# A change to a kernel

A Trainium2 kernel in raw Bass. Each change is traced through the code before it is run; then its result is given, and at the end why.

## The inputs

From the reference program:

~~~python
D_MODEL = 2048
BATCH = 1
SEQ = 256
DEPTH = 2
N_MIXERS = 2
N_S5 = (DEPTH + 1) // 2
N_DSA = DEPTH // 2
S5_GROUP = 16
S5_GROUPS = D_MODEL // S5_GROUP
S5_STATE = 64
DT_MIN = 0.001
DT_MAX = 0.1
N_HEADS = 16
HEAD_DIM = D_MODEL // N_HEADS
IDX_HEADS = 16
IDX_DIM = 64
TOPK_MAX = 256
Q_BLOCK = 128
ROPE_THETA = 10000.0
DSA_IN = 3 * D_MODEL + IDX_HEADS * IDX_DIM + IDX_HEADS + IDX_DIM
D_FF = ((8 * D_MODEL // 3 + 255) // 256) * 256
ALPHA = (2.0 * DEPTH) ** 0.25
BETA = (8.0 * DEPTH) ** -0.25
LN_EPS = 1e-5
kernel_name = "hybrid_s5_dsa_deepnorm_adaln"
_drawn_inputs = setup_inputs
def setup_inputs(seed: int = 0) -> dict:
    key = jax.random.key(seed)
    ks = jax.random.split(key, 24)
    f32 = jnp.float32
    D = D_MODEL
    def nrm(k, shape, scale):
        return jax.random.normal(k, shape, f32) * scale
    x = nrm(ks[0], (BATCH, SEQ, D), 1.0)
    c = nrm(ks[1], (BATCH, D), 1.0)
    positions = (jax.random.randint(ks[2], (BATCH, 1), 0, 4096) + jnp.arange(SEQ)[None, :]).astype(jnp.int32)
    ada_w = nrm(ks[3], (DEPTH, D, 6 * D), 0.1 * D ** -0.5)
    ada_b = nrm(ks[4], (DEPTH, 6 * D), 0.01)
    ln_g = 1.0 + nrm(ks[5], (DEPTH, 2, D), 0.02)
    ln_b = nrm(ks[6], (DEPTH, 2, D), 0.02)
    s5_in_w = nrm(ks[7], (N_S5, D, D), D ** -0.5)
    n_idx = jnp.arange(S5_STATE, dtype=f32)
    s5_a_re = -0.5 * jnp.exp(nrm(ks[8], (N_S5, S5_GROUPS, S5_STATE), 0.05))
    s5_a_im = math.pi * n_idx + nrm(ks[9], (N_S5, S5_GROUPS, S5_STATE), 0.05)
    s5_log_dt = jax.random.uniform(ks[10], (N_S5, S5_GROUPS), f32, math.log(DT_MIN), math.log(DT_MAX))
    s5_b_re = nrm(ks[11], (N_S5, S5_GROUPS, S5_STATE, S5_GROUP), (2 * S5_GROUP) ** -0.5)
    s5_b_im = nrm(ks[12], (N_S5, S5_GROUPS, S5_STATE, S5_GROUP), (2 * S5_GROUP) ** -0.5)
    s5_c_re = nrm(ks[13], (N_S5, S5_GROUPS, S5_GROUP, S5_STATE), S5_STATE ** -0.5)
    s5_c_im = nrm(ks[14], (N_S5, S5_GROUPS, S5_GROUP, S5_STATE), S5_STATE ** -0.5)
    s5_d = nrm(ks[15], (N_S5, D), 1.0)
    s5_glu_w = nrm(ks[16], (N_S5, D, 2 * D), D ** -0.5)
    s5_glu_w = s5_glu_w.at[:, :, :D].multiply(BETA)
    s5_glu_b = nrm(ks[17], (N_S5, 2 * D), 0.01)
    dsa_in_w = nrm(ks[18], (N_DSA, D, DSA_IN), D ** -0.5)
    dsa_out_w = nrm(ks[19], (N_DSA, D, D), BETA * D ** -0.5)
    ffn_w_in = nrm(ks[20], (DEPTH, D, 2 * D_FF), D ** -0.5)
    ffn_w_out = nrm(ks[21], (DEPTH, D_FF, D), BETA * D_FF ** -0.5)
    return {"x": x, "c": c, "positions": positions, "ada_w": ada_w, "ada_b": ada_b,
            "ln_g": ln_g, "ln_b": ln_b, "s5_in_w": s5_in_w, "s5_a_re": s5_a_re, "s5_a_im": s5_a_im,
            "s5_log_dt": s5_log_dt, "s5_b_re": s5_b_re, "s5_b_im": s5_b_im, "s5_c_re": s5_c_re,
            "s5_c_im": s5_c_im, "s5_d": s5_d, "s5_glu_w": s5_glu_w, "s5_glu_b": s5_glu_b,
            "dsa_in_w": dsa_in_w, "dsa_out_w": dsa_out_w, "ffn_w_in": ffn_w_in, "ffn_w_out": ffn_w_out}
def setup_inputs(seed=0):
    import zlib
    import numpy as np
    out = dict(_drawn_inputs(seed))
    spreads = {}
    factors = {'ada_b': 4.95,
     's5_a_re': 64.0,
     's5_a_im': 36.584,
     's5_log_dt': 37.856,
     's5_b_re': 48.496,
     's5_b_im': 51.208,
     's5_c_re': 49.584,
     's5_c_im': 49.576,
     's5_glu_b': 8.0}
    for name, (base, spread) in spreads.items():
        noise = np.random.default_rng([zlib.crc32(name.encode()), seed]).standard_normal(out[name].shape)
        drawn = base * np.exp(spread * noise) if base else spread * noise
        out[name] = __import__('jax').numpy.asarray(drawn.astype(out[name].dtype))
    for name, factor in factors.items():
        out[name] = (out[name] * factor).astype(out[name].dtype)
    return out
~~~

## The kernel

This version passes the check below. Parts that the changes do not touch are left out, as marked.

~~~python
from contextlib import ExitStack
import numpy as np
import concourse.bass as bass
from concourse import mybir
F32 = mybir.dt.float32
F32R = mybir.dt.float32r
I32 = mybir.dt.int32
ALU = mybir.AluOpType
ACT = mybir.ActivationFunctionType
AXX = mybir.AxisListType.X
ds = bass.ds
P = 128
SEQ = 256
TOK = SEQ // P
D = 2048
KT = D // P
# ... lines 17 to 24 left out
GSIZE = 16
STATE = 64
# ... lines 27 to 29 left out
NB = 512
# ... lines 31 to 33 left out
RING = 4
# ... lines 35 to 53 left out
PAIRS = GROUPS // 2
# ... lines 55 to 74 left out
def build(nc, x, c, positions, ada_w, ada_b, ln_g, ln_b, s5_in_w, s5_a_re, s5_a_im, s5_log_dt, s5_b_re, s5_b_im,
          s5_c_re, s5_c_im, s5_d, s5_glu_w, s5_glu_b, dsa_in_w, dsa_out_w, ffn_w_in, ffn_w_out, consts, out):
    ctx = ExitStack()
    with ctx:
        K = 1024
# ... lines 80 to 92 left out
        ctx.enter_context(nc.sbuf_tensor("slab", [P, top[0] // 4], F32))
# ... lines 94 to 127 left out
        ident = at("ident", "ident", [P, P])
# ... lines 129 to 146 left out
        Btab = [[at(f"B{d}_{ri}_tab", w, [P, KT, P], plus=ri * 8 * K) for ri in range(2)] for d, w in ((0, "aT_hi"), (1, "aT_lo"))]
# ... lines 148 to 154 left out
        Bnat = [at("Bnat_re", "w_hi", [P, STATE, GSIZE]), at("Bnat_im", "w_hi", [P, STATE, GSIZE], plus=4 * K)]
# ... lines 156 to 160 left out
        BLdiag = [at("BLdiag_re", "w_lo", [P, PAIRS, 2, GSIZE]), at("BLdiag_im", "w_lo", [P, PAIRS, 2, GSIZE], plus=8 * K)]
# ... lines 162 to 171 left out
        parn = pre("parn", [P, P])
        cdn = pre("cdn", [2 * KT, P])
        biasn = pre("biasn", [P, P])
        pos_i = pre("pos_i", [P, TOK], I32)
# ... lines 176 to 178 left out
        a_im = pre("a_im", [P, STATE])
        ldt = pre("ldt", [P, 1])
# ... lines 181 to 213 left out
        PS = [ctx.enter_context(nc.psum_tensor("psA", [P, TOK, NB], F32)),
              ctx.enter_context(nc.psum_tensor("psB", [P, TOK, NB], F32))]
        T = ctx.enter_context(nc.psum_tensor("psT", [P, 2, NB], F32))
        M = ctx.enter_context(nc.psum_tensor("psM", [P, 2, NB], F32))
        keys = M[:, 0, SEQ:2 * SEQ].rearrange("p (t c) -> p t c", t=TOK)
        def sem(name):
            return ctx.enter_context(nc.semaphore(name))
        w_landed = [sem(f"w_landed{n}") for n in range(RING)]
        w_hi_ready, w_lo_ready, w_used = sem("w_hi_ready"), sem("w_lo_ready"), sem("w_used")
        raw_landed = [sem(f"raw_landed{n}") for n in range(KT // UK)]
        ada_landed = [sem(f"ada_landed{n}") for n in range(ARING)]
        acc_split = sem("acc_split")
        ada_used, brow_landed, chunk_summed, chunk_stored = (sem("ada_used"), sem("brow_landed"), sem("chunk_summed"),
                                                          sem("chunk_stored"))
        col_landed = [sem(f"col_landed{n}") for n in range(CRING + 4)]
        rows_read, rows_turned, cols_added = sem("rows_read"), sem("rows_turned"), sem("cols_added")
        col_used, bias_landed, bias_ready = sem("col_used"), sem("bias_landed"), sem("bias_ready")
        ps_free = [sem("psA_free"), sem("psB_free")]
        T_full, T_hi, T_free = sem("T_full"), sem("T_hi"), sem("T_free")
        rope_ready, rows_landed, row_used = sem("rope_ready"), [sem("rows_landed0"), sem("rows_landed1")], sem("row_used")
        glub_landed, sigmoid_done = sem("glub_landed"), sem("sigmoid_done")
        xn_ready, scale_ready, h_hi, h_ready = sem("xn_ready"), sem("scale_ready"), sem("h_hi"), sem("h_ready")
        var_ready, std_ready = sem("var_ready"), sem("std_ready")
        gained, half_full, last_landed = sem("gained"), sem("half_full"), sem("last_landed")
        dve = sem("dve")
# ... lines 239 to 244 stand in the diff
        bdiag_ready, b_turned, b_stored = sem("bdiag_ready"), sem("b_turned"), sem("b_stored")
        scaled_ready, scaled_turned, scaled_stored = sem("scaled_ready"), sem("scaled_turned"), sem("scaled_stored")
        imag_turned, imag_stored = sem("imag_turned"), sem("imag_stored")
        pair_full, pair_masked, c_scaled = sem("pair_full"), sem("pair_masked"), sem("c_scaled")
        part_free, part_added = [sem("part_free0"), sem("part_free1")], sem("part_added")
        bu_full, bu_read_act, bu_read_dve = sem("bu_full"), sem("bu_read_act"), sem("bu_read_dve")
        rec, y_full, gelu_done, g_hi, s5_done = (
            sem("rec"), sem("y_full"), sem("gelu_done"), sem("g_hi"), sem("s5_done"))
        diag_ready, x_scaled = sem("diag_ready"), sem("x_scaled")
        gbias_landed, gate_ready, gate_full, gate_done = sem("gbias_landed"), sem("gate_ready"), sem("gate_full"), sem("gate_done")
        idx_full, idx_relu, idx_read = sem("idx_full"), sem("idx_relu"), sem("idx_read")
        key_raw, key_turned = sem("key_raw"), sem("key_turned")
        lg_read = sem("lg_read")
        lg_full, lg_ready, exp_done, p_ready, pT_full, pT_ready, o_full, o_hi, o_ready = (
            sem("lg_full"), sem("lg_ready"), sem("exp_done"), sem("p_ready"), sem("pT_full"), sem("pT_ready"),
            sem("o_full"), sem("o_hi"), sem("o_ready"))
        out_ready, out_landed = sem("out_ready"), sem("out_landed")
        class Run:
            def __init__(self, kind, n, w, col, row=0, units=KT // UK, layer=0, part=0, ada=(), dense=None, before=None):
                self.kind, self.n, self.w, self.row, self.units = kind, n, w, row, units
# ... lines 265 to 269 left out
                self.per = self.blocks * units
# ... lines 271 to 275 left out
        for layer in range(DEPTH):
            if layer == 1:
                runs += [Run("rope", 4, dsa_in_w[0], (0, NB), layer=1, dense=(22, 3, 4, 19), before="ln"),
                         Run("idx", 1, dsa_in_w[0], (3 * D, 3 * D + NB), layer=1, ada=[(0, 1, 25)]),
                         Run("ki", 1, dsa_in_w[0], (3 * D + IDX_HEADS * IDX_DIM, 0), units=KT // KEY_K, layer=1),
# ... lines 281 to 318 left out
        AHEAD = RING - 1
# ... lines 320 to 323 left out
        def rounded(u):
            return u + 1 if u < glu.unit else u + 1 - glu.units
        def split(r, i, s):
            return (s == 1 and i == r.n - 1 and splits_last(r)) or (s == 0 and i == 0 and r.before == "ln")
        def next_of(r):
            return None if r is runs[-1] else runs[runs.index(r) + 1]
        slots, tenants, held = [], [], [-1] * (2 * RING)
        for r in runs:
            for i in range(r.n):
                for n in range(r.per):
                    if whole(r, i, n // r.units):
                        slots.append(None)
                        tenants.append(None)
                        continue
                    slot = min(range(2 * RING if split(r, i, n // r.units) else RING), key=lambda k: (held[k], -k))
                    slots.append(slot)
                    tenants.append(held[slot])
                    held[slot] = len(slots) - 1
        def high(u):
            return w_hi[:, slots[u]] if slots[u] < RING else w_hi_more[:, slots[u] - RING]
        def low(u):
            return w_lo[:, slots[u]] if slots[u] < RING else w_lo_more[:, slots[u] - RING]
# ... lines 346 to 416 left out
        def input_bank(n, g):
            if n > 4:
                q = 4 * (n - 4) + g
                return (PS[0], PS[1], T)[q // 2 % 3][:, q % 2]
            return PS[g // 2][:, g % 2] if n % 2 or n == 4 else (T, M)[g // 2][:, g % 2]
        def gate_bank(j):
            return M[:, 0] if j % 2 else PS[0][:, 1]
# ... lines 424 to 428 left out
        def states_of(n, g):
            bank = input_bank(n, g).rearrange("p (f r c) -> p c r f", f=2, r=2)
            half, f = divmod(2 * n, 8)
            return st[:, :, half, g, :, f:f + 2], bank
# ... lines 433 to 444 left out
        def product(r, i, s):
            if r is s5_in:
                return placed.index((i, r.units - 1, s)) + 1
            return r.unit + i * r.per + (s + 1) * r.units
        def cols(i, s):
            return slice(i * (2 * NB) + s * NB, i * (2 * NB) + s * NB + NB)
        block = ctx.enter_context(nc.Block())
# ... lines 452 to 469 stand in the diff
                ring = 6 if q < EARLY else ARING
                if u == 4:
                    sp.wait_ge(h_ready, s5_in.h0 + 4)
                if u >= ring:
                    sp.wait_ge(ada_used, u - ring + 1)
                sp.dma_start(ada_tile(q, k),
                             ada_w[layer, k * P:(k + 1) * P, c0 + (q - chunk0) * AW:c0 + (q - chunk0 + 1) * AW]
                             ).then_inc(ada_landed[k % ARING], 16)
            def col_unit(a):
                v, k, half = col_place(a)
                c0 = (D, 0, 2 * D, 4 * D, 3 * D)[v] + half * CW
                if col_tenant(a) >= 0:
                    sp.wait_ge(col_used, col_tenant(a) + 1)
                elif col_slot(a)[0] == CRING:
                    sp.wait_ge(pair_full, 4)
                    sp.wait_ge(scaled_ready, 2)
                sp.dma_start(col_tile(a), ada_w[0, k * P:(k + 1) * P, c0:c0 + CW]).then_inc(col_landed[col_slot(a)[0]], 16)
            def w_unit(r, i, n):
                slot = (r.unit + i * r.per + n) % RING
                s, k = divmod(n, r.units)
# ... lines 490 to 492 left out
                if r is key_run:
                    row = r.row + k * KEY_K * P
                    sp.dma_start(key_tile(w_raw[:, slot]),
                                 r.w[row:row + KEY_K * P, col:col + KEY_W].rearrange("(k p) n -> p k n", p=P)
                                 ).then_inc(w_landed[slot], 16)
                    return
                row = r.row + k * UK * P
                sp.dma_start(w_raw[:, slot], r.w[row:row + UK * P, col:col + NB].rearrange("(k p) n -> p k n", p=P)
                             ).then_inc(w_landed[slot], 16)
            def raw_unit(k):
                row, col = k * UK * P, glu.col[0]
                sp.dma_start(glu_raw[k][:], glu.w[row:row + UK * P, col:col + NB].rearrange("(k p) n -> p k n", p=P)
                             ).then_inc(raw_landed[k], 16)
# ... lines 506 to 513 stand in the diff
                    for ri, src in ((0, s5_c_re), (1, s5_c_im)):
                        sp.dma_start(Cnat[ri][:], src[0].rearrange("(t g) q n -> (g q) t n", g=8)).then_inc(cm_landed, 16)
            x_chunk(0)
            for n in range(len(placed)):
                if n < RING:
                    sp.wait_ge(col_used, CRING + n + 1)
                else:
                    sp.wait_ge(w_lo_ready, n - RING + 1)
# ... lines 522 to 526 left out
                if n >= 2:
                    for q_, k in ada_units(s5_in, 0, n - 2):
                        if q_ + k == 0:
                            sp.wait_ge(col_used, FRONT)
                        ada_unit(q_, k)
            for r in runs:
                if r is glu:
                    for a in range(FRONT, COLS):
                        m = a - FRONT
                        if m < RING:
                            sp.wait_ge(w_lo_ready, glu.unit - RING + m + 1)
                        elif m == RING:
                            sp.wait_ge(ada_used, EARLY * AU)
                        elif m == 6:
                            sp.wait_ge(T_full, s5_in.turn + 3)
                        col_unit(a)
                    sp.wait_ge(bu_full, 8)
                for i in range(r.n if r is not s5_in else 0):
                    q = chunk_of(r, i)
                    for n in range(r.per):
                        u = r.unit + i * r.per + n
                        if whole(r, i, n // r.units):
                            raw_unit(n)
                        elif r is glu and i == 0 and n < r.units + RING:
                            sp.wait_ge(col_used, glu_after(n - r.units))
                        else:
                            sp.wait_ge(w_lo_ready, rounded(u - RING))
                        if not whole(r, i, n // r.units):
                            w_unit(r, i, n)
                        if r.dense and i * r.per + n >= 2:
                            for q_, k in ada_units(r, 0, i * r.per + n - 2):
                                if r is glu and (q_, k) == (EARLY, 0):
                                    sp.wait_ge(y_full, len(PIECES))
                                if r.before == "ln" and (q_, k) == (r.dense[0], 0):
                                    sp.wait_ge(w_used, product(r, 0, 0))
                                ada_unit(q_, k)
                        if q is not None:
                            if i == 1 and n == 0 and r.before == "ln":
                                sp.wait_ge(w_used, product(r, 0, 0))
# ... lines 566 to 568 left out
            for n in range(4 * TOK):
                t, chunk = divmod(n, 4)
                sp.wait_ge(out_ready, n + 1)
                sp.dma_start(out.rearrange("b (a p) d -> p (b a) d", p=P)[:, t, chunk * NB:(chunk + 1) * NB],
                             xz[:, t, chunk * NB:(chunk + 1) * NB]).then_inc(out_landed, 16)
            sp.wait_ge(out_landed, 16 * 4 * TOK)
        @block.gpsimd
        def _(pool):
            nc.gpsimd.memset(ident[:], 0.0).then_inc(const_ready, 1)
# ... lines 578 to 636 left out
            for which, src in ((0, ln_g), (1, ln_b)):
# ... lines 638 to 642 left out
        def _(act):
            sent = [0]
            def hi_unit(u):
                act.wait_ge(w_landed[u % RING], ((rounded(u) - 1) // RING + 1) * 16)
                if tenants[u] >= 0:
                    act.wait_ge(w_used, tenants[u] + 1)
                elif slots[u] >= RING:
                    act.wait_ge(s5_done, 8)
                if key_run.unit <= u < key_run.unit + key_run.per:
                    nc.scalar.activation(key_flat(high(u)), key_flat(w_raw[:, u % RING]), ACT.Copy).then_inc(w_hi_ready, 1)
                else:
                    nc.scalar.activation(high(u), w_raw[:, u % RING], ACT.Copy).then_inc(w_hi_ready, 1)
                sent[0] = u + 1
# ... lines 656 to 662 stand in the diff
            act.wait_ge(pe_prep, 1)
            nc.scalar.activation(csil[:], T[:, 0, 0:KT], ACT.Silu).then_inc(act_prep, 1)
            nc.scalar.activation(dcol[:], T[:, 0, KT:2 * KT], ACT.Copy)
            nc.scalar.activation(modcol[:], T[:, 0, 2 * P:3 * P], ACT.Copy).then_inc(bias_ready, 1)
            nc.scalar.activation(parT[:], T[:, 0, P:2 * P], ACT.Copy).then_inc(act_prep, 1)
# ... lines 668 to 673 stand in the diff
                    nc.scalar.activation(Cmask[ri][:, :, par, :], Cnat[ri][:], ACT.Copy,
                                         scale=cst[:, (96, 98 + P)[ri] + par:(97, 99 + P)[ri] + par]).then_inc(cmask_ready, 1)
            def stored(tab, n, full, done):
                act.wait_ge(full, n + 1)
                j = n % 4
                nc.scalar.activation(tab[n // 4][:, 4 * j:4 * j + 4, :],
                                     PS[n % 2][:, n // 2 % 2].rearrange("p (j m) -> p j m", m=P), ACT.Copy).then_inc(done, 1)
            def spread(n):
                act.wait_ge(bbar_turned, n + 1)
                ri, p4 = divmod(n, 4)
                bank = PS[n % 2][:, n // 2 % 2].rearrange("p (k g o) -> p k g o", k=4, o=2)
                for par in range(2):
                    rows = slice(64 * par, 64 * par + 64)
                    ins = nc.scalar.activation(Bdiag[ri][rows, :, par, 4 * p4:4 * p4 + 4].rearrange("p g k -> p k g"),
                                               bank[rows, :, :, par], ACT.Copy)
                ins.then_inc(bdiag_ready, 1)
            def read_row(half):
                act.wait_ge(col_used, (half + 1) * VUNITS)
                nc.scalar.activation(front_row[:, half], M[:, 0], ACT.Copy).then_inc(rows_read, 1)
# ... lines 693 to 705 left out
            for n in range(8):
                stored(Ctab[0], n, c_turned, c_stored)
            act.wait_ge(constants, 4)
            for n in range(8):
                spread(n)
# ... lines 711 to 724 stand in the diff
            def std(norm, t):
                act.wait_ge(var_ready, TOK * norm + t + 1)
                nc.scalar.activation(rstd[:, t, 1:2], rstd[:, t, 0:1], ACT.Sqrt).then_inc(std_ready, 1)
# ... lines 728 to 741 left out
            def across(r):
# ... lines 743 to 745 left out
                hi_to(end - r.units, r.units, end)
# ... lines 747 to 751 left out
                hi_unit(u)
                std(new.norm, 0)
                hi_unit(u + 1)
                half_h(new, 0, 0)
                hi_unit(u + 2)
                half_h(new, 0, 1)
                hi_unit(u + 3)
                half_h(new, 0, 2)
                hi_unit(u + 4)
                half_h(new, 0, 3)
                hi_unit(u + 5)
# ... lines 763 to 786 left out
            def s5():
# ... lines 788 to 804 left out
                nc.scalar.activation(late_row[:], M[:, 1], ACT.Copy).then_inc(rows_read, 1)
# ... lines 806 to 819 left out
            def attention():
                A = TOK * HEADS
                for a in range(A + 3):
# ... lines 823 to 834 left out
                    if a >= 6 and a % 4 == 2:
# ... lines 836 to 838 left out
                        nc.scalar.activation(hT_hi[:, h:h + 4, t * P:(t + 1) * P],
                                             M[:, g % 2].rearrange("p (h t) -> p h t", t=P), ACT.Copy).then_inc(o_hi, 1)
            def finish(r, i, s):
                if (r.kind == "u" and i == 0) or r.kind == "v" or (r.kind == "ff" and s == 0):
                    act.wait_ge(w_used, product(r, i, s))
                if r.kind == "u" and i == 0:
                    nc.scalar.activation(stg[s][:], PS[s][:], ACT.Copy).then_inc(ps_free[s], 1)
                if r.kind == "ff" and s == 0:
                    act.wait_ge(ps_free[1], r.use[1] + i)
                    nc.scalar.activation(stg[0][:], PS[0][:], ACT.Silu).then_inc(ps_free[0], 1)
# ... lines 849 to 851 left out
                if r.kind == "v":
                    nc.scalar.activation(v[:, :, cols(i, s)], PS[s][:], ACT.Copy).then_inc(ps_free[s], 1)
                if r.kind == "ki":
                    act.wait_ge(w_used, product(r, 0, 0))
                    nc.scalar.activation(kiT[0:r.width], M[0:r.width, 0, 0:SEQ], ACT.Copy).then_inc(key_raw, 1)
# ... lines 857 to 876 left out
            for r in runs:
# ... lines 878 to 881 left out
                if r is s5_in:
                    for n in range(len(placed)):
                        if n in (6, 8):
                            act.wait_ge(w_used, n)
                            s = (n - 6) // 2
                            nc.scalar.activation(partial[:, s], PS[s][:], ACT.Copy).then_inc(part_free[s], 1)
# ... lines 888 to 924 left out
        def _(vec):
# ... lines 926 to 932 left out
            def lo_unit(u):
                vec.wait_ge(w_hi_ready, rounded(u))
                if key_run.unit <= u < key_run.unit + key_run.per:
                    V.tensor_tensor(key_flat(low(u)), key_flat(w_raw[:, u % RING]), key_flat(high(u)).bitcast(F32), ALU.subtract
                                    ).then_inc(w_lo_ready, 1)
                else:
                    V.tensor_tensor(low(u), w_raw[:, u % RING], high(u).bitcast(F32), ALU.subtract).then_inc(w_lo_ready, 1)
                sent[0] = u + 1
# ... lines 941 to 960 left out
            def store_chunk(q):
                chunk0, _, _, gate, column = streamed(q)
                vec.wait_ge(chunk_summed, q + 1)
                if gate is not None:
                    vec.wait_ge(brow_landed, (q - not_gates(q) + 1) * 16)
                    c = gate * D + (q - chunk0) * AW
                    V.scalar_tensor_tensor(out=grow[:, c:c + AW], in0=M[:, 1], scalar=1.0,
                                           in1=brow[:], op0=ALU.add, op1=ALU.add).then_inc(chunk_stored, 1)
                else:
                    c = column + (q - chunk0) * (AW // P)
                    if q >= EARLY:
                        link(V.tensor_tensor(diagonal[:], M[:, 1].rearrange("p (j c) -> p j c", c=P),
                                             ident[:].unsqueeze(1).to_broadcast([P, AW // P, P]), ALU.mult))
                        link(V.reduce_sum(picked[:], diagonal[:], AXX))
                    V.tensor_tensor(modcol[:, c:c + AW // P], modcol[:, c:c + AW // P],
                                    picked[:] if q >= EARLY else M[:, 1, 0:AW // P], ALU.add
                                    ).then_inc(chunk_stored, 1)
            def add_columns():
                vec.wait_ge(rows_turned, 3)
                col = modcol[:, 3 * KT:4 * KT].rearrange("p (j b) -> p j b", b=4)
                V.tensor_tensor(col, col, M[:, 1].rearrange("p (b j r) -> p j b r", b=4, r=32)[:, :, :, 0], ALU.add
                                ).then_inc(cols_added, 1)
            def front_columns(half):
                vec.wait_ge(rows_turned, half + 1)
                turned = M[:, 1].rearrange("p (b j r) -> p j b r", b=4, r=32)[:, :, :, 0]
                at_ = slice(half * KT // 2, (half + 1) * KT // 2)
                for v, c in ((0, KT), (1, 0)):
                    col = modcol[:, c + half * KT // 2:c + (half + 1) * KT // 2].rearrange("p (j b) -> p j b", b=4)
                    V.tensor_tensor(col, col, turned[:, 2 * v:2 * v + 2], ALU.add).then_inc(cols_added, 1)
                vec.wait_ge(cols_added, 2 * half + 2)
# ... lines 991 to 997 stand in the diff
            V.tensor_scalar(decay[:], a_re[:], dt[:], None, ALU.mult).then_inc(dve_prep, 1)
            for t in range(TOK):
                V.tensor_scalar(ang[:, t * 64:t * 64 + 64], cst[:, 0:64], pos_f[:, t:t + 1], None, ALU.mult)
# ... lines 1001 to 1022 left out
            link(V.tensor_tensor(q1[:], a_im[:], a_im[:], ALU.mult))
# ... lines 1024 to 1026 left out
            link(V.tensor_tensor(q1[:], lam[1][:], a_im[:], ALU.mult))
# ... lines 1028 to 1030 left out
            link(V.tensor_tensor(q1[:], num[:], a_im[:], ALU.mult))
            link(V.tensor_tensor(q0[:], q0[:], q1[:], ALU.subtract))
            link(V.tensor_tensor(coef[1][:], q0[:], den[:], ALU.mult))
            vec.wait_ge(b_landed, 32)
            wide = [coef[ri][:].unsqueeze(2).to_broadcast([P, STATE, GSIZE]) for ri in range(2)]
            V.tensor_tensor(Btmp[0][:], Bnat[0][:], wide[0], ALU.mult)
# ... lines 1037 to 1081 left out
            def masked(n):
                vec.wait_ge(pair_full, n + 1)
                V.tensor_tensor(K0[:, 4 * n:4 * n + 4], PS[n % 2][:, n // 2 % 2].rearrange("p (j m) -> p j m", m=P),
# ... lines 1085 to 1096 stand in the diff
                at_ = (2 * r.layer + (r.kind == "ff")) * 2 * KT
                shift, scale = modcol[:, at_:at_ + KT], modcol[:, at_ + KT:at_ + 2 * KT]
                gain, bias = parT[:, r.norm * KT:r.norm * KT + KT], parT[:, 64 + r.norm * KT:64 + r.norm * KT + KT]
# ... lines 1100 to 1121 left out
            def half_finish(r, norm, t):
# ... lines 1123 to 1128 left out
                ins = V.tensor_tensor(stg[1][:, t], PS[1][:, t], other, ALU.add if r.kind == "glu" else ALU.mult)
# ... lines 1130 to 1213 left out
            def states(slot):
                now, before = streams(slot), streams(slot - 1) if slot else []
                for j, (h, f) in enumerate(now):
                    c = slot + 1 - LEAD * h
                    if c > 1:
                        vec.wait_ge(rec, 6 * (slot - 1) + (5 + j if len(before) and before[j] == (h, f) else 6))
# ... lines 1220 to 1224 left out
                for j, (h, f) in enumerate(now):
                    vec.wait_ge(rec, 6 * slot + j + 1)
                    V.tensor_tensor(tmp[:, h, :, :, f], prod[:, :, h, :, 0, f].rearrange("p w g f -> p g w f"),
                                    prod[:, :, h, :, 1, f].rearrange("p w g f -> p g w f"), ALU.add).then_inc(rec, 1)
                for j, (h, f) in enumerate(now):
                    c = slot + 1 - LEAD * h
                    vec.wait_ge(rec, 6 * slot + j + 3)
# ... lines 1232 to 1372 left out
            def finish(r, i, s):
                full = r.use[s] + i + 1
                if r.kind == "z":
# ... lines 1376 to 1379 left out
                    V.tensor_tensor(stg[s][:], PS[s][:], g, ALU.mult).then_inc(ps_free[s], 1)
# ... lines 1381 to 1386 left out
                if r.kind == "glu":
# ... lines 1388 to 1390 left out
                    V.tensor_tensor(stg[s][:], PS[s][:], glub[:, s].unsqueeze(1).to_broadcast([P, TOK, NB]), ALU.add
# ... lines 1392 to 1400 left out
                if r.kind == "u" and i == 1:
# ... lines 1402 to 1404 left out
                    V.tensor_tensor(stg[s][:], PS[s][:], partial[:, s], ALU.add).then_inc(ps_free[s], 1)
                    vec.wait_ge(ps_free[s], r.n)
                    vec.sem_inc(part_added, 1)
                if r.kind == "ff" and s == 1:
                    vec.wait_ge(ps_free[0], r.use[0] + i + 1)
                    vec.wait_ge(w_used, product(r, i, 1))
                    V.tensor_tensor(stg[1][:], stg[0][:], PS[1][:], ALU.mult).then_inc(ps_free[1], 1)
# ... lines 1412 to 1420 left out
            for r in runs:
                if r.before == "s5":
                    s5()
                elif r.before == "attention":
                    attention()
                if r is s5_in:
# ... lines 1427 to 1433 stand in the diff
                        if n == product(r, 1, 0):
                            finish(r, 1, 0)
                        if n == 12:
# ... lines 1437 to 1444 left out
                for i in range(r.n if r is not s5_in else 0):
                    u = r.unit + i * r.per
                    last = closing(r, i)
                    for n in range(r.per):
                        if split(r, i, n // r.units):
# ... lines 1450 to 1452 left out
                        if r.blocks == 2 and n == r.units:
# ... lines 1454 to 1467 left out
                        if r.kind == "glu" and n == r.units + 2:
# ... lines 1469 to 1475 left out
        def _(pe):
# ... lines 1477 to 1487 left out
            def sum_chunk(q):
                if q:
                    pe.wait_ge(chunk_stored, q)
                if q in (0, EARLY):
                    pe.wait_ge(cols_added, 5 if q else 4)
# ... lines 1493 to 1496 left out
                else:
                    pe.wait_ge(ada_used, (q + 1) * AU)
                    for j in range(AW // P):
                        ins = MM(M[:, 1, j:j + 1], ada_sum(q)[:, j * P:(j + 1) * P], ones[:, 0:1].bitcast(F32), start=True, stop=True)
                ins.then_inc(chunk_summed, 1)
            def col_units(first, end):
                for a in range(first, end, HALVES):
                    v, k, _ = col_place(a)
                    if a < FRONT:
# ... lines 1506 to 1509 left out
                        for w in range(2):
                            for b in range(2):
                                row = 32 * (2 * w + b)
                                ins = MM(M[row:row + 32, 0], csil[:, k:k + 1].to_broadcast([P, 32]),
# ... lines 1514 to 1520 left out
                    for half in range(HALVES):
                        for b in range(2):
                            row = 32 * (2 * half + b)
                            ins = MM(M[row:row + 32, v % 2], csil[:, k:k + 1].to_broadcast([P, 32]),
                                     col_tile(a + half)[:, b * NB:(b + 1) * NB], start=k == 0, stop=k == AU - 1)
                        ins.then_inc(col_used, 1)
            def turn_row(v, bank, row):
                pe.wait_ge(rows_read, v + 1)
                for b in range(4):
                    ins = nc.tensor.transpose(bank[:, b * P:(b + 1) * P], row[:, b * P:(b + 1) * P], ident[:])
# ... lines 1531 to 1533 left out
            def half_turn(r, t, g):
                pe.wait_ge(xn_ready, 4 * TOK * r.norm + 4 * t + g + 1)
                pe.wait_ge(T_free, r.hturn + max(0, 4 * t + g - 1))
                for j in range(4):
# ... lines 1538 to 1546 stand in the diff
                if n >= 4:
                    pe.wait_ge(c_stored, n - 3)
                ri, f0 = n // 4, 4 * (n % 4)
                pe.wait_ge(cmask_ready, 2 * ri + 2)
                for k in range(4):
                    ins = nc.tensor.transpose(PS[n % 2][:, n // 2 % 2, k * P:(k + 1) * P],
                                              Cmask[ri][:, f0 + k].rearrange("p a n -> p (a n)"), ident[:])
                ins.then_inc(c_turned, 1)
            def turn_bbar(n):
# ... lines 1556 to 1561 left out
                for k in range(4):
                    ins = nc.tensor.transpose(PS[n % 2][:, n // 2 % 2, k * P:(k + 1) * P],
                                              Bbar[ri][:, 4 * p4 + k].rearrange("p a n -> p (a n)"), ident[:])
                ins.then_inc(bbar_turned, 1)
            def turn_diag(n, diag, last_read, counted, stored, full):
                ri, f0 = n // 4, 4 * (n % 4)
                pe.wait_ge(*((last_read, n + counted) if n < 4 else (stored, n - 3)))
                for k in range(4):
                    f = f0 + k
                    ins = nc.tensor.transpose(PS[n % 2][:, n // 2 % 2, k * P:(k + 1) * P],
                                              diag[ri][:, 4 * f:4 * f + 4].rearrange("p g a k -> p (g a k)"), ident[:])
                ins.then_inc(full, 1)
            def in_pair(n):
                pe.wait_ge(b_stored, n + 5)
                for k in range(4):
                    f = 4 * n + k
                    for ri in range(2):
                        ins = MM(PS[n % 2][:, n // 2 % 2, k * P:(k + 1) * P],
# ... lines 1580 to 1585 left out
            for ri in range(2):
                ins = nc.tensor.transpose(T[:, 1, ri * P:ri * P + P], lam_twice[ri][:].rearrange("p a n -> p (a n)"), ident[:])
# ... lines 1588 to 1601 left out
            for n in range(4):
                turn_diag(n, Bdiag, bdiag_ready, 5, b_stored, b_turned)
# ... lines 1604 to 1606 left out
            for n in range(4, 8):
                turn_diag(n, Bdiag, bdiag_ready, 5, b_stored, b_turned)
# ... lines 1609 to 1612 left out
            pe.wait_ge(scaled_ready, 1)
            for n in range(2):
                turn_diag(n, BLdiag, pair_masked, 1, scaled_stored, scaled_turned)
            turn_row(0, M[:, 1], front_row[:, 0])
            in_pair(3)
            pe.wait_ge(lam_spread, 1)
            turn_x(s5_in, 0)
            turn_diag(2, BLdiag, pair_masked, 1, scaled_stored, scaled_turned)
            pe.wait_ge(scaled_ready, 2)
# ... lines 1622 to 1640 stand in the diff
                    if n == 15:
                        turn_x(r, 3)
                    if n in (25, 27, 31):
# ... lines 1644 to 1656 left out
            def inputs(n):
# ... lines 1658 to 1666 left out
                for f2 in range(2):
                    f = 2 * n + f2
                    for ri in range(2):
                        for d in range(2):
                            for g in range(4):
                                rows, c0 = slice(32 * g, 32 * g + 32), (2 * f2 + ri) * CHUNKS
                                ins = MM(input_bank(n, g)[:, c0 + d:c0 + CHUNKS], Btab[d][ri][rows, f, :],
# ... lines 1674 to 1676 left out
            def outputs_place(n, f, d):
                at0 = (f % 4 * 2 + d) * HALF
                return (T if PIECES[n][0] else PS[1])[:, f // 4 % 2, at0:at0 + HALF]
# ... lines 1680 to 1708 left out
            def s5():
                at_ = [FRONT]
                def units(n):
# ... lines 1712 to 1947 left out
~~~

## The check

Each version is built for the chip and then run in the instruction-level simulator with its race detector on. The run must end, and the outputs must be finite and agree with the reference within bounds. A version can fail by a data race, a semaphore race, a deadlock, NaN or inf, wrong values, a read of memory that it has not written, or a refusal by the build. The simulator fills memory that was never written with NaN and refuses most reads of bytes that still belong to an earlier tile.

## Change 1, to the kernel above

~~~diff
--- before.py
+++ after.py
@@ -239,6 +239,7 @@
         const_ready, constants = sem("const_ready"), sem("constants")
         x_landed = [sem(f"x_landed{g}") for g in range(4)]
         in_landed, b_landed, cm_landed = sem("in_landed"), sem("b_landed"), sem("cm_landed")
+        dt_landed, cdn_landed, par_landed = sem("dt_landed"), sem("cdn_landed"), sem("par_landed")
         pe_prep, act_prep, dve_prep = sem("pe_prep"), sem("act_prep"), sem("dve_prep")
         lam_ready, lam_turned, lam_spread, cmask_ready = sem("lam_ready"), sem("lam_turned"), sem("lam_spread"), sem("cmask_ready")
         c_turned, c_stored, bbar_ready, bbar_turned = sem("c_turned"), sem("c_stored"), sem("bbar_ready"), sem("bbar_turned")
@@ -452,18 +453,14 @@
         @block.sync
         def _(sp):
             sp.dma_start(cst[:], consts).then_inc(in_landed, 16)
-            sp.dma_start(cdn[0:KT], c.rearrange("b (t p) -> (b t) p", p=P)).then_inc(in_landed, 16)
-            sp.dma_start(cdn[KT:2 * KT], s5_d.rearrange("b (t p) -> (b t) p", p=P)).then_inc(in_landed, 16)
-            sp.dma_start(parn[0:64], ln_g.rearrange("i j (t p) -> (i j t) p", p=P)).then_inc(in_landed, 16)
-            sp.dma_start(parn[64:128], ln_b.rearrange("i j (t p) -> (i j t) p", p=P)).then_inc(in_landed, 16)
+            sp.dma_start(a_im[:], s5_a_im[0]).then_inc(in_landed, 16)
             sp.dma_start(a_re[:], s5_a_re[0]).then_inc(in_landed, 16)
-            sp.dma_start(a_im[:], s5_a_im[0]).then_inc(in_landed, 16)
-            sp.dma_start(ldt[:], s5_log_dt[0].rearrange("(g o) -> g o", o=1)).then_inc(in_landed, 16)
+            sp.dma_start(Bnat[0][:], s5_b_re[0]).then_inc(b_landed, 16)
+            sp.dma_start(Bnat[1][:], s5_b_im[0]).then_inc(b_landed, 16)
             for row, c0 in ((0, 0), (32, 3 * D)):
                 for layer in range(DEPTH):
                     sp.dma_start(biasn[64 * layer + row:64 * layer + row + 32],
                                  ada_b[layer, c0:c0 + 2 * D].rearrange("(a p) -> a p", p=P)).then_inc(bias_landed, 16)
-            sp.dma_start(pos_i[:], positions.rearrange("b (a p) -> p (b a)", p=P), allow_slow_non_contiguous=True).then_inc(in_landed, 16)
             def ada_unit(q, k):
                 chunk0, layer, c0, _, _ = streamed(q)
                 u = q * AU + k
@@ -506,8 +503,6 @@
             def x_chunk(g):
                 chunk = slice(g * NB, (g + 1) * NB)
                 sp.dma_start(xz[:, :, chunk], x.rearrange("b (a p) d -> p (b a) d", p=P)[:, :, chunk]).then_inc(x_landed[g], 16)
-            sp.dma_start(Bnat[0][:], s5_b_re[0]).then_inc(b_landed, 16)
-            sp.dma_start(Bnat[1][:], s5_b_im[0]).then_inc(b_landed, 16)
             for a in range(VUNITS):
                 col_unit(a)
                 if a == 3:
@@ -656,7 +651,13 @@
             def hi_to(place, most, end):
                 for u in ready_at(sent[0], place, most, end):
                     hi_unit(u)
-            act.wait_ge(in_landed, 16 * 9)
+            act.dma_start(ldt[:], s5_log_dt[0].rearrange("(g o) -> g o", o=1)).then_inc(dt_landed, 16)
+            act.dma_start(pos_i[:], positions.rearrange("b (a p) -> p (b a)", p=P), allow_slow_non_contiguous=True).then_inc(dt_landed, 16)
+            act.dma_start(cdn[0:KT], c.rearrange("b (t p) -> (b t) p", p=P)).then_inc(cdn_landed, 16)
+            act.dma_start(cdn[KT:2 * KT], s5_d.rearrange("b (t p) -> (b t) p", p=P)).then_inc(cdn_landed, 16)
+            act.dma_start(parn[0:64], ln_g.rearrange("i j (t p) -> (i j t) p", p=P)).then_inc(par_landed, 16)
+            act.dma_start(parn[64:128], ln_b.rearrange("i j (t p) -> (i j t) p", p=P)).then_inc(par_landed, 16)
+            act.wait_ge(dt_landed, 32)
             nc.scalar.activation(dt[:], ldt[:], ACT.Exp).then_inc(act_prep, 1)
             act.wait_ge(dve_prep, 1)
             nc.scalar.activation(mag[:], decay[:], ACT.Exp).then_inc(act_prep, 1)
@@ -668,6 +669,7 @@
             act.wait_ge(dve_prep, 2)
             nc.scalar.activation(sinv[:], turns[:], ACT.Sin)
             nc.scalar.activation(cosv[:], quarter[:], ACT.Sin).then_inc(act_prep, 1)
+            act.wait_ge(in_landed, 16 * 3)
             act.wait_ge(cm_landed, 32)
             for ri in range(2):
                 for par in range(2):
@@ -711,14 +713,16 @@
             for n in range(8):
                 stored(Btab[0], n, b_turned, b_stored)
             read_row(0)
-            for n in range(3):
+            for n in range(2):
                 stored(Btab[1], n, scaled_turned, scaled_stored)
+            act.wait_ge(scaled_ready, 1)
+            hi_unit(0)
+            stored(Btab[1], 2, scaled_turned, scaled_stored)
             make_h(0)
             act.wait_ge(pair_full, 4)
             act.wait_ge(scaled_ready, 2)
             h_high(0)
             stored(Btab[1], 3, scaled_turned, scaled_stored)
-            hi_unit(0)
             hi_unit(1)
             make_h(1)
             h_high(1)
@@ -991,7 +995,8 @@
                 V.tensor_scalar(scol[:, at_], modcol[:, KT + half * KT // 2:KT + (half + 1) * KT // 2], 1.0, None, ALU.add)
                 V.tensor_copy(bcol[:, at_], modcol[:, half * KT // 2:(half + 1) * KT // 2]).then_inc(scale_ready, 1)
             vec.sem_inc(rope_ready, 1)
-            vec.wait_ge(in_landed, 16 * 9)
+            vec.wait_ge(in_landed, 16 * 3)
+            vec.wait_ge(dt_landed, 32)
             vec.wait_ge(act_prep, 1)
             V.tensor_copy(pos_f[:], pos_i[:])
             link(V.tensor_scalar(ang[:, 192:256], a_im[:], dt[:], None, ALU.mult))
@@ -1085,12 +1090,15 @@
                                 cst[:, 98:98 + P].unsqueeze(1).to_broadcast([P, 4, P]), ALU.mult).then_inc(pair_masked, 1)
             def store_imag(n):
                 vec.wait_ge(imag_turned, n + 1)
-                V.tensor_copy(Btab[1][1][:, 4 * n:4 * n + 4, :], PS[n % 2][:, n // 2].rearrange("p (j m) -> p j m", m=P)
+                bank = M[:, 1] if n == 3 else PS[n % 2][:, n // 2]
+                V.tensor_copy(Btab[1][1][:, 4 * n:4 * n + 4, :], bank.rearrange("p (j m) -> p j m", m=P)
                               ).then_inc(imag_stored, 1)
             vec.wait_ge(bdiag_ready, 8)
             times_lam(pairs(BLdiag[0], True), pairs(BLdiag[1], True), [pairs(b, True) for b in Bdiag], True, scaled_ready, masked)
             front_columns(0)
             masked(3)
+            vec.wait_ge(scaled_turned, 2)
+            lo_unit(0)
             for n in range(3):
                 store_imag(n)
             def make_scale(r):
@@ -1427,7 +1435,6 @@
                     h_low(0)
                     store_imag(3)
                     vec.wait_ge(scaled_turned, 4)
-                    lo_unit(0)
                     lo_unit(1)
                     h_low(1)
                     for n in range(len(placed)):
@@ -1538,9 +1545,10 @@
                     ins = nc.tensor.transpose(T[:, g % 2, j * P:(j + 1) * P], xz[:, t, g * NB + j * P:g * NB + (j + 1) * P], ident[:])
                 ins.then_inc(T_full, 1)
             pe.wait_ge(constants, 2)
-            pe.wait_ge(in_landed, 16 * 9)
+            pe.wait_ge(cdn_landed, 32)
             nc.tensor.transpose(T[:, 0, 0:2 * KT], cdn[:], ident[0:2 * KT, 0:2 * KT])
             pe.wait_ge(bias_landed, 64)
+            pe.wait_ge(par_landed, 32)
             nc.tensor.transpose(T[:, 0, 2 * P:3 * P], biasn[:], ident[:])
             nc.tensor.transpose(T[:, 0, P:2 * P], parn[:], ident[:]).then_inc(pe_prep, 1)
             def turn_mask(n):
@@ -1622,19 +1630,25 @@
             for n in range(4, 7):
                 turn_diag(n, BLdiag, pair_masked, 1, scaled_stored, imag_turned)
             turn_diag(3, BLdiag, pair_masked, 1, scaled_stored, scaled_turned)
-            turn_diag(7, BLdiag, pair_masked, 1, scaled_stored, imag_turned)
+            pe.wait_ge(cols_added, 2)
+            for k in range(4):
+                ins = nc.tensor.transpose(M[:, 1, k * P:(k + 1) * P],
+                                          BLdiag[1][:, 48 + 4 * k:52 + 4 * k].rearrange("p g a k -> p (g a k)"), ident[:])
+            ins.then_inc(imag_turned, 1)
             col_units(VUNITS, MIXED)
             turn_x(s5_in, 1)
             def projection():
                 r = s5_in
                 pe.wait_ge(pair_masked, 4)
-                pe.wait_ge(scaled_stored, 4)
-                pe.wait_ge(imag_stored, 4)
+                pe.wait_ge(scaled_stored, 3)
+                pe.wait_ge(imag_stored, 3)
                 for n, (i, k, s) in enumerate(placed):
+                    if n == 1:
+                        pe.wait_ge(scaled_stored, 4)
                     if 0 < n <= len(beside):
                         col_units(MIXED + sum(beside[:n - 1]), MIXED + sum(beside[:n]))
                     if n == 13:
-                        pe.wait_ge(cols_added, 2)
+                        pe.wait_ge(imag_stored, 4)
                         turn_row(1, M[:, 1], front_row[:, 1])
                     if n == 14:
                         turn_x(r, 2)
~~~

### Trace

1. The hunks, in order.
 - Semaphores `dt_landed`, `cdn_landed`, `par_landed` are added.
 - SP: `in_landed` keeps three DMAs (`cst`, `a_im`, `a_re`). The `Bnat` loads move up, and six small loads leave the queue.
 - SP: the old `Bnat` loads before the `col_unit` loop are removed.
 - ACT: it issues the six small loads and waits `dt_landed` 32 in place of `in_landed` 144.
 - ACT: `in_landed` 48 is awaited before the `Cmask` activations.
 - ACT: `hi_unit(0)` moves ahead of `stored(Btab[1], 2, ...)`, behind `scaled_ready` 1.
 - DVE: it waits `in_landed` 48 and `dt_landed` 32.
 - DVE: `store_imag(3)` reads `M[:, 1]`. `lo_unit(0)` moves ahead of `store_imag(0..2)`, behind `scaled_turned` 2.
 - DVE: the old `lo_unit(0)` is removed.
 - PE: the preparation waits become `cdn_landed` 32 and `par_landed` 32.
 - PE: imaginary turn 7 goes to `M[:, 1]` behind `cols_added` 2. The projection's entry waits drop to 3 and 3, with `scaled_stored` 4 at n == 1 and `imag_stored` 4 at n == 13.

2. Input counts. `in_landed` receives `cst`, `a_im`, `a_re`: 3 × 16 = 48, and both printed waits ask 48, the full total. `dt_landed` receives `ldt` and `pos_i`: 32. `cdn_landed` and `par_landed` receive two loads each: 32. The Trainium skill, on DMA, warns that a partial count shared by DMAs in flight proves nothing. Each printed wait here is on the whole sum, so every participant has landed. ACT is also an issuer the skill allows for plain copies.

3. Does every reader still have its wait? `Exp` of `ldt` follows `dt_landed` 32. `decay` and `ang` on DVE use `a_re`, `a_im`, `cst`, `pos_i`, after both waits. PE reads `cdn` after `cdn_landed` 32, and `parn` and `biasn` after theirs. `Cmask` uses `cst` after `in_landed` 48. `Bnat` is read after `vec.wait_ge(b_landed, 32)`. These close. Pool's lines 578 to 636 are left out, so any wait there is not judged.

4. Bank `M[:, 1]`. PE writes `turn_row(0, M[:, 1], ...)`; DVE reads it in `front_columns(0)` with two increments of `cols_added`; PE then waits `cols_added` 2 and transposes turn 7 there. DVE reads that in `store_imag(3)` after `imag_turned` 4. PE's next printed write, `turn_row(1, M[:, 1], ...)`, is after `imag_stored` 4. `front_columns(0)` itself has `vec.wait_ge(cols_added, 2 * half + 2)` behind its two reads of the bank. The bank is ordered in the printed lines.

5. Projection entry. Turns 0 and 2 use `PS[0]`; imaginary turns 4 and 6 use `PS[0]` and turn 5 uses `PS[1][:, 0]`. `imag_stored` 3 and `scaled_stored` 3 clear these. In the `PS` banks only real turn 3, in `PS[1][:, 1]`, is outstanding, and n == 1 waits `scaled_stored` 4. That suffices if `placed[0]` has s = 0; the definition of `placed` is left out.

6. Does the early `hi_unit(0)` form a cycle? It waits `w_landed[0]`, whose load waits `col_used` of CRING + 1. ACT has passed `read_row(0)`, hence `col_used` VUNITS. CRING and VUNITS are left out; if CRING + 1 is at most VUNITS the load does not need a later PE step. PE turn 6 needs `scaled_stored` 3, which follows `hi_unit(0)` on ACT, while `lo_unit(0)` needs only `w_hi_ready` 1 and `scaled_turned` 2. No printed cycle.

7. Which bytes does `lo_unit(0)` write? `low(u)` is `w_lo[:, slots[u]]`. For the first unit `held` is all -1, and the choice is `min(range(RING), key=lambda k: (held[k], -k))`. The keys are (-1, 0), (-1, -1), (-1, -2), (-1, -3), so the smallest is k = 3. The `split` form with eight slots would give 7, and `hi_unit` would then wait `s5_done` 8 during S5 preparation, which the passing code cannot do. So slots[0] = 3, not 0.

8. Slot size. The slot holds UK × 512 fp32. The projection's loop names `n in (25, 27, 31)`, and `cols` gives two 1024-column steps of two blocks, so `placed` has 4 × units entries. Reaching n = 31 takes units of at least 8; with units = 8, UK = 2 and a slot is 4 KiB. Slot 3 is bytes 12 KiB to 16 KiB of `w_lo`. UK = 1 would put slot 3 at 6 to 8 KiB.

9. Tenants of those bytes. `BLdiag_re` is [P, 64, 2, 16] fp32 = 8 KiB at offset 0. `BLdiag_im` is 8 KiB at `plus=8 * K`. One pair takes 128 bytes, so 12 to 16 KiB holds `BLdiag[1]` pairs 32 to 63.

10. Who still reads them? `turn_diag` n = 4 reads imaginary pairs 0 to 15, n = 5 pairs 16 to 31, n = 6 pairs 32 to 47. The new block reads `BLdiag[1][:, 48 + 4 * k:52 + 4 * k]`, pairs 48 to 63. So turn 6 and the new turn 7 read exactly slot 3. Before the change `lo_unit(0)` stood after `store_imag(3)`, which waits `imag_turned` 4, so both reads were done.

11. Does anything now order the write behind the reads? The printed chain is `vec.wait_ge(scaled_turned, 2)`, then `lo_unit(0)` with `w_hi_ready` 1, then `store_imag(0)`, the first wait on `imag_turned`. `scaled_turned` 2 covers real turns 0 and 1, that is `BLdiag_re` pairs 0 to 31, bytes 0 to 4 KiB. That matches slot 0, not slot 3. `w_hi_ready` 1 comes from ACT after `scaled_stored` 2 and `scaled_ready` 1, none of which follows an imaginary turn.

12. The opposite order? PE turn 6 waits `scaled_stored` 3 and turn 7 adds `cols_added` 2; neither waits `w_lo_ready`. ACT's `stored(Btab[1], 2, ...)` follows `hi_unit(0)` but not DVE's subtraction. PE reads and DVE's write are therefore unordered both ways, and the Trainium skill says the engines run independently and synchronise only through semaphores. If the write wins, `Btab[1][1]` also receives weight residues.
 With UK = 1 the clash would be with real turn 3, pairs 48 to 63 of `BLdiag_re`, also behind no `scaled_turned` 4. The finding does not hang on UK = 2.

13. Weighing. The input semaphores and the `M[:, 1]` hand-over close. The moved `lo_unit(0)` writes `w_lo` slot 3 while PE has yet to transpose `BLdiag[1]` from it. The absence of an ordering edge holds on every schedule, so a race report is the expected first failure, ahead of the wrong values it may cause. A cycle through the unseen CRING or a Pool wait is the smaller alternative.

Verdict before the run: it fails with a data race (chance of passing: 10 in 100).

### Result

The version failed with a data race.

~~~text
RaceCondition: Single-core race (core 0)
WRITE(w_hi_55) without proper synchronization with prior op READ(wide_tmp1_142) which is DVE instruction #74, but this WRITE is only synchronized with DVE instructions through #70.
Prior Instruction I-6393 : DVE TensorTensor wait:S[dve]>=31 out=[dt.float32@BLdiag_im_140_set:[[2048, 128], [1, 2048]]] in=[dt.float32@BLdiag_im_140_set:[[2048, 128], [1, 2048]], dt.float32@wide_tmp1_142_set:[[2048, 128], [1, 2048]]] op=AluOpType.add  update:S[scaled_ready]++1
Current Instruction I-3221 : ACT Activation wait:S[w_landed0]>=16 out=[dt.float32r@w_hi_55_set+3072:[[4096, 128], [1, 1024]]] in=[dt.float32@w_raw_54_set:[[4096, 128], [1, 1024]], 0, 1, 0] func=ActivationFunctionType.Copy  update:S[w_hi_ready]++1
~~~

## Trying a fix

The message concerns `w_hi`, not the `w_lo` clash of steps 7 to 12. ACT's `hi_unit(0)` writes `w_hi` from element 3072 for 1024 elements, slot 3. Its bytes overlap `wide_tmp1`, which DVE #74, the add producing the imaginary half, still reads; that add itself increments `scaled_ready`. The new `act.wait_ge(scaled_ready, 1)` counts only the real half, so it does not cover #74; the message has synchronization only through #70. Formerly `hi_unit(0)` followed `scaled_ready` 2. The same move on DVE has a second gap: `lo_unit(0)` overwrites `BLdiag[1]` pairs 32 to 63 before imaginary turns 6 and 7 are known to be done. ACT must wait for count 2 at the moved call; DVE must wait for `imag_turned` 4. Placing `lo_unit(0)` after `store_imag(0..2)` keeps it ahead of `store_imag(3)` and `h_low(0)`.

~~~diff
--- before.py
+++ after.py
@@ -716,5 +716,5 @@
             for n in range(2):
                 stored(Btab[1], n, scaled_turned, scaled_stored)
-            act.wait_ge(scaled_ready, 1)
+            act.wait_ge(scaled_ready, 2)
             hi_unit(0)
             stored(Btab[1], 2, scaled_turned, scaled_stored)
@@ -1098,8 +1098,8 @@
             front_columns(0)
             masked(3)
-            vec.wait_ge(scaled_turned, 2)
-            lo_unit(0)
             for n in range(3):
                 store_imag(n)
+            vec.wait_ge(imag_turned, 4)
+            lo_unit(0)
             def make_scale(r):
                 at_ = (2 * r.layer + (r.kind == "ff")) * 2 * KT
~~~

Count 2 puts the `w_hi` write after the add named in the message, and `imag_turned` 4 puts the `w_lo` write after both reads of slot 3. PE turn 7 needs `scaled_stored` 3, `pair_masked` 4 and `cols_added` 2, none behind `lo_unit(0)`, so no cycle shows. Left-out tenants, the contents of `placed` and the lowered projection waits remain the risk; passing is still likelier. Chance of passing: 80 in 100.

The patched version passed the check.

The run confirms for the simulator that the patched version is race-free and ends with right values; it was not run on a chip. The patch cures both faults, but neither hunk was tested alone, and no report named the `w_lo` one. Given up: `hi_unit(0)` no longer overlaps the imaginary half, and `lo_unit(0)` now follows `store_imag(0..2)`. That count 1 means the real half rests on the left-out `times_lam`.

## Why change 1 failed

The rule that decides the case is on the Trainium skill's architecture page: engines run in parallel and only semaphores order them. Before the change `hi_unit(0)` stood behind ACT's wait for `scaled_ready` 2, and `lo_unit(0)` behind `store_imag(3)`, whose wait is `imag_turned` 4. On a chip the early high write could add weight bytes into the imaginary half; whether timing lets this happen is not run.

The trace in hindsight. The forecast of a data race was right, but through another pair. Steps 7 to 12 derived slot 3 and found the unordered `lo_unit(0)` write; the run stopped at the write in `w_hi`. Step 6 examined that call only for a cycle and did not ask what its bytes held.

The message confirms slot 3 and the 4 KiB slot, so UK = 2. The `w_lo` race follows from the printed code, though no report names it; the patched version orders that write behind `imag_turned` 4. Its pass settles for the simulator the doubts of steps 3, 5 and 6, which rested on left-out lines (Pool's waits, `placed`, CRING).

To carry over. When a write is moved ahead of a wait, compute which bytes it really covers, in a ring from the slot that the allocator gives it. Then check for every buffer the step fills, here the high and the low one, that the waits still in front of it cover the last read and the last write of those bytes by their earlier tenants.
